# A change to a kernel

A Trainium2 kernel in raw Bass. Each change is traced through the code before it is run; then its result is given, and at the end why.

## The inputs

From the reference program:

~~~python
D_MODEL = 1024
BATCH = 1
SEQ = 512
DEPTH = 1
DEC_BATCH = 1
DEC_SEQ = 1024
PAST_LEN = 128
GRID_W = 64
N_ATTN_HEADS = 8
HEAD_DIM = 64
ATTN_WIDTH = N_ATTN_HEADS * HEAD_DIM
WIN_ROWS_MAX = 8
WIN_COLS = 16
CONV_WIDTH = D_MODEL - ATTN_WIDTH
CONV_GROUPS = 8
CONV_K = 31
IN_COLS = 3 * ATTN_WIDTH + 2 * CONV_WIDTH
N_EXPERTS = 16
EC_FACTOR = 2
D_EXPERT = 2816
N_MOD = 6
EPS = 1e-6
kernel_name = "hymba_na_conformer_ec_encoder"
_drawn_inputs = setup_inputs
def setup_inputs(seed: int = 0) -> dict:
    key = jax.random.key(seed)
    ks = jax.random.split(key, 24)
    f32 = jnp.float32
    nrm = lambda k, shape, s: (jax.random.normal(k, shape, f32) * s).astype(f32)
    return {
        "x_prompt": nrm(ks[0], (BATCH, SEQ, D_MODEL), 1.0),
        "x_sample": nrm(ks[1], (DEC_BATCH, DEC_SEQ, D_MODEL), 1.0),
        "c_prompt": nrm(ks[2], (BATCH, D_MODEL), 1.0),
        "c_sample": nrm(ks[3], (DEC_BATCH, D_MODEL), 1.0),
        "ada_w": nrm(ks[4], (D_MODEL, N_MOD * D_MODEL), 0.5 * D_MODEL ** -0.5),
        "ada_b": nrm(ks[5], (N_MOD * D_MODEL,), 0.01),
        "norm1_g": 1.0 + nrm(ks[6], (D_MODEL,), 0.01),
        "w_in": nrm(ks[7], (D_MODEL, IN_COLS), D_MODEL ** -0.5),
        "q_norm_g": 1.0 + nrm(ks[8], (HEAD_DIM,), 0.01),
        "k_norm_g": 1.0 + nrm(ks[9], (HEAD_DIM,), 0.01),
        "rpb": nrm(ks[10], (N_ATTN_HEADS, 2 * WIN_ROWS_MAX - 1, 2 * WIN_COLS - 1), 0.1),
        "conv_w": nrm(ks[11], (CONV_K, CONV_WIDTH), CONV_K ** -0.5),
        "conv_b": nrm(ks[12], (CONV_WIDTH,), 0.01),
        "conv_ln_g": 1.0 + nrm(ks[13], (CONV_WIDTH,), 0.01),
        "conv_ln_b": nrm(ks[14], (CONV_WIDTH,), 0.01),
        "w_out": nrm(ks[15], (D_MODEL, D_MODEL), D_MODEL ** -0.5),
        "norm2_g": 1.0 + nrm(ks[16], (D_MODEL,), 0.01),
        "w_router": nrm(ks[17], (D_MODEL, N_EXPERTS), D_MODEL ** -0.5),
        "w_gate": nrm(ks[18], (N_EXPERTS, D_MODEL, D_EXPERT), D_MODEL ** -0.5),
        "w_up": nrm(ks[19], (N_EXPERTS, D_MODEL, D_EXPERT), D_MODEL ** -0.5),
        "w_down": nrm(ks[20], (N_EXPERTS, D_EXPERT, D_MODEL), D_EXPERT ** -0.5),
    }
def setup_inputs(seed=0):
    import zlib
    import numpy as np
    out = dict(_drawn_inputs(seed))
    spreads = {}
    factors = {'ada_b': 6.957,
     'norm1_g': 8.0,
     'q_norm_g': 8.0,
     'k_norm_g': 8.0,
     'rpb': 8.0,
     'conv_b': 8.0,
     'conv_ln_g': 8.0,
     'conv_ln_b': 29.766,
     'norm2_g': 8.0}
    for name, (base, spread) in spreads.items():
        noise = np.random.default_rng([zlib.crc32(name.encode()), seed]).standard_normal(out[name].shape)
        drawn = base * np.exp(spread * noise) if base else spread * noise
        out[name] = jnp.asarray(drawn.astype(out[name].dtype))
    for name, factor in factors.items():
        out[name] = (out[name] * factor).astype(out[name].dtype)
    return out
~~~

## The kernel

This version passes the check below. Parts that the changes do not touch are left out, as marked.

~~~python
import itertools
from contextlib import ExitStack
import numpy as np
import concourse.bass as bass
from concourse import mybir
F32 = mybir.dt.float32
F32R = mybir.dt.float32r
U32 = mybir.dt.uint32
ALU = mybir.AluOpType
ACT = mybir.ActivationFunctionType
AX = mybir.AxisListType
P = 128
D = 1024
KD = D // P
PROMPT, SAMPLE = 512, 1024
# ... lines 16 to 18 left out
MODS = 6
HEADS, DH = 8, 64
# ... lines 21 to 24 left out
CONV_K = 31
PAD = CONV_K // 2
EXPERTS, FACTOR, FF = 16, 2, 2816
EPS = 1e-6
CAP_P = FACTOR * PROMPT // EXPERTS
CAP_S = FACTOR * SAMPLE // EXPERTS
CAP = CAP_P + CAP_S
# ... lines 32 to 39 left out
BIAS_COLS = 1024
# ... lines 41 to 51 left out
MIX_ORDER = list(range(PROMPT // P, TILES)) + list(range(PROMPT // P))
CHUNK_ORDER = [MIX_ORDER[4 * n] // 4 for n in range(TILES // 4)]
# ... lines 54 to 62 left out
def program(nc, A, outs):
# ... lines 64 to 71 left out
    ada_d = dram("ada_d", [2, MODS * D])
# ... lines 73 to 86 left out
    with g:
        ident = sb(g, "ident", [P, P])
# ... lines 89 to 94 left out
        modq = sb(g, "modq", [P, 2, 2, KD])
# ... lines 96 to 142 left out
H_ORDER = ([(0, 0), (1, 0), (2, 0), (3, 0), (0, 1), (1, 1), (2, 1), (3, 1), (0, 2), (1, 2), (2, 2), (3, 2)] +
# ... lines 144 to 167 left out
def front(nc, A, sem, sb, ps, ada_d, rows_of, x_d, qk_d, conv_d, v_d, vw_d,
# ... lines 169 to 197 left out
    LAST = NZ - 1
# ... lines 199 to 213 left out
    with ExitStack() as c:
# ... lines 215 to 297 left out
        def parts(store):
# ... lines 299 to 304 left out
        with nc.Block() as block:
# ... lines 306 to 309 left out
            def _(sp):
# ... lines 311 to 317 left out
                def load_aw(i):
                    sp.wait_ge(ada_half, i - PAIRS_K + 1 if i < PAIRS_K + HALF_SLOTS else i - HALF_SLOTS + 1)
                    m, half = divmod(i, 2)
# ... lines 321 to 412 left out
            def _(pe):
                done = [0]
                def fill(bank, count):
                    for _ in range(count):
                        pe.matmul(bank[:, 0:P], ident[:, :], ident[:, :], start=True, stop=True)
# ... lines 418 to 438 left out
                def ada(i):
                    m, half = divmod(i, 2)
# ... lines 441 to 582 left out
            def _(act):
# ... lines 584 to 593 left out
                def square_x(t):
# ... lines 595 to 598 left out
                    act.activation(st[:, 1, t:t + 1], st[:, 0, t:t + 1], ACT.Ln, bias=eps_col[:, :],
                                   scale=1.0 / D).then_inc(lnx_done, 1)
# ... lines 601 to 605 left out
                def modulate(k, n):
                    grp, cols = min(n, 1), chunk(n)
# ... lines 608 to 611 left out
                    act.activation(h_hi[:, k, cols], xhT[:, k, cols], ACT.Identity, bias=modv[:, grp, 0, k:k + 1],
                                   scale=a1[:, grp, k:k + 1]).then_inc(h_hi_ready, 1)
# ... lines 614 to 676 left out
                for s in range(NZ + 3):
# ... lines 678 to 680 left out
                    if s in FIRST_TAP:
# ... lines 682 to 685 left out
                        act.activation(acc[j % 2], u[j % 2][:, 0:AW], ACT.Identity, bias=convp[:, j, CONV_K:CONV_K + 1],
                                       scale=convp[:, j, 0:1]).then_inc(first_taps, 1)
# ... lines 688 to 708 left out
                    for job in jobs[s]:
                        kind, j, n = job
                        if kind in ("var", "ss"):
                            act.wait_ge(side_act, sum(s_act[:index[job] + 1]))
                            row, counter = (lnr, ln_r) if kind == "var" else (rr, qk_r)
                            act.activation(row[:, chunk(n)], row[:, chunk(n)], ACT.Exp, scale=-0.5).then_inc(counter, 1)
# ... lines 715 to 721 left out
                    for j in range(4):
                        if s == LN_STEP[j] + 1:
                            act.wait_ge(ln_norm, NCH * (j + 1))
                            act.activation(acc[j % 2], acc[j % 2], ACT.Silu, bias=convp[:, j, CONV_K + 2:CONV_K + 3],
                                           scale=convp[:, j, CONV_K + 1:CONV_K + 2]).then_inc(ln_out, 1)
# ... lines 727 to 741 left out
            def tap(dve, j, t):
# ... lines 743 to 747 left out
                dve.scalar_tensor_tensor(out=dst, in0=src, scalar=convp[:, j, t:t + 1], in1=dst,
                                         op0=ALU.mult, op1=ALU.add).then_inc(conv_taps, 1)
            @block.vector
            def _(dve):
                taps = 0
                def pair_rows(q):
# ... lines 754 to 756 left out
                    dve.tensor_tensor(ada_sb[:, q % 2, 0:P], psS[:, q % 2, 0:P], pair_bias[:, q * P:(q + 1) * P],
                                      ALU.add).then_inc(ada_row, 1)
                def pair_mods(q):
                    dve.wait_ge(ada_turned, q + 1)
                    turned, ks = pair_turned_at(q), slice(2 * q, 2 * q + 2)
                    dve.tensor_copy(modv[:, :, 0, ks], turned[:, 0:2, 0:2]).then_inc(mod_ready, 1)
                    for grp in range(2):
                        dve.scalar_tensor_tensor(out=a1[:, grp, ks], in0=turned[:, grp, 2:4], scalar=1.0, in1=vecs[:, ks],
                                                 op0=ALU.add, op1=ALU.mult).then_inc(mod_ready, 1)
                def ada_rows(m):
# ... lines 767 to 775 left out
                    dve.tensor_tensor(ada_sb[:, m % 2, :], rows_at(m), ada_b2[:, m, :], ALU.add).then_inc(ada_row, 1)
                def mod(m):
                    dve.wait_ge(ada_turned, MOD_TURN[m])
                    for grp in range(2):
                        if m == 3:
                            dve.tensor_copy(by_k(modv[:, grp, 2, :]), turned_at(m, grp)).then_inc(mod_ready, 1)
                        else:
                            dve.scalar_tensor_tensor(out=by_k(a2[:, grp, :]), in0=turned_at(m, grp), scalar=1.0,
                                                     in1=by_k(vecs[:, KD:2 * KD]), op0=ALU.add, op1=ALU.mult).then_inc(mod_ready, 1)
# ... lines 785 to 798 left out
                def normalise(t):
                    dve.wait_ge(r_done, t + 1)
                    dve.tensor_scalar(xt[:, t, :], xt[:, t, :], st[:, 3, t:t + 1], None, ALU.mult).then_inc(xn_ready, 1)
# ... lines 802 to 804 left out
                def low_part(k, n):
                    i, grp, cols = H_ORDER.index((k, n)) + 1, min(n, 1), chunk(n)
                    dve.wait_ge(h_hi_ready, i)
                    dve.tensor_scalar(xhT[:, k, cols], xhT[:, k, cols], a1[:, grp, k:k + 1], modv[:, grp, 0, k:k + 1],
                                      ALU.mult, ALU.add).then_inc(hm_ready, 1)
                    dve.wait_ge(hm_ready, i)
                    dve.tensor_tensor(h_lo[:, k, cols], xhT[:, k, cols], h_hi[:, k, cols].bitcast(F32),
                                      ALU.subtract).then_inc(h_lo_ready, 1)
# ... lines 813 to 859 left out
                for s in range(1, NZ + 3):
# ... lines 861 to 880 left out
                    for job in jobs[s]:
                        kind, j, n = job
                        if kind == "var":
                            dve.wait_ge(ln_r, NCH * j + n + 1)
                            dve.tensor_tensor(acc[j % 2][:, conv_cols(n)], acc[j % 2][:, conv_cols(n)], lnr[:, chunk(n)],
                                              ALU.mult).then_inc(ln_norm, 1)
                        elif kind == "ss":
# ... lines 888 to 892 left out
                            dve.tensor_tensor(out, out, r, ALU.mult).then_inc(qk_out, 1)
                    if s < NZ:
                        kind, j = Z_TILES[s]
                        if kind == "value":
# ... lines 897 to 904 left out
                            dve.tensor_tensor(u[j % 2][:, U_S + PAD:U_S + PAD + SAMPLE], p1, sg[:, PROMPT:TOKENS],
                                              ALU.mult).then_inc(z_dve, 1)
# ... lines 907 to 910 left out
    first = row * GRID_W + KEY_COL0[j]
# ... lines 912 to 922 left out
def attend(nc, A, sem, sb, ps, store_counts, qk_d, v_d, vw_d, ada_d, conv_d, ident, attn, bias_p, bias_s, qk0, v, conv, wo, mh, ml, gate1, wr, w_raw):
# ... lines 924 to 935 left out
    conv_loaded, gate_loaded, wr_loaded = sem(f"conv_loaded{CHUNK_ORDER[0]}"), sem("gate1_loaded"), sem("w_router_loaded")
# ... lines 937 to 939 left out
    with ExitStack() as c:
# ... lines 941 to 951 left out
        bias = sb(c, "bias", [P, 4, 3, BIAS_COLS])
# ... lines 953 to 967 left out
        with nc.Block() as block:
            @block.sync
            def _(sp):
# ... lines 971 to 975 left out
                def biases(h):
                    if h >= 6:
                        sp.wait_ge(s_biased, 2 * NB * 2)
                    sp.dma_start(bias[:, (h - 2) % 4], A["bias"][h]).then_inc(bias_loaded[(h - 2) % 4], 16)
# ... lines 980 to 997 left out
                for grp in range(2):
                    sp.dma_start(gate1[:, grp, :], ada_d[grp:grp + 1, 2 * D:3 * D].to_broadcast([P, D])).then_inc(gate_loaded, 16)
                sp.dma_start(wr[:, :], A["router"]).then_inc(wr_loaded, 16)
            @block.tensor
            def _(pe):
                def scores(i):
# ... lines 1004 to 1009 left out
                    lo = DH * (h % 2)
# ... lines 1011 to 1022 left out
                def fill(bank, count):
                    for _ in range(count):
                        pe.matmul(bank[:, 0:P], ident[:, :], ident[:, :], start=True, stop=True)
# ... lines 1026 to 1056 left out
            def _(dve):
                for u in range(PAIRS + 4):
                    if u < PAIRS:
# ... lines 1060 to 1066 left out
                        for i in (2 * u, 2 * u + 1):
# ... lines 1068 to 1070 left out
                            dve.tensor_tensor_reduce(out=sc[:, i % 2, 0:w], in0=psS[:, i % 4, 0:w],
                                                     in1=bias_of(h + i % 2, s, j), scale=-1.0, scalar=3e38,
                                                     op0=ALU.add, op1=ALU.min, accum_out=nm[:, i % 4:i % 4 + 1]).then_inc(s_biased, 1)
                    if 1 <= u < PAIRS + 1:
# ... lines 1075 to 1079 left out
                        for i in (e, e + 1):
                            dve.tensor_scalar(pr[:, i % PR, 0:w], pr[:, i % PR, 0:w], rs[:, i % 4:i % 4 + 1], None,
                                              ALU.mult).then_inc(p_scaled, 1)
# ... lines 1083 to 1090 left out
                    if u == PAIRS - 2:
                        dve.wait_ge(m_hi, 1)
                        dve.tensor_tensor(ml[:, 0, 4:8], conv[:, 0, :, 0:P], mh[:, 0, 4:8].bitcast(F32), ALU.subtract)
                    if u == PAIRS:
                        dve.wait_ge(m_hi, 2)
                        dve.tensor_tensor(ml[:, 0, 0:4], attn[:, :, FIRST], mh[:, 0, 0:4].bitcast(F32),
                                          ALU.subtract).then_inc(m_lo, 1)
                    if u in (PAIRS, PAIRS + 1):
                        k = u - PAIRS
                        dve.wait_ge(w_hi_ready, k + 1)
                        dve.tensor_tensor(wo[:, k, 1, :], w_raw[:, k, :], wo[:, k, 0, :].bitcast(F32),
                                          ALU.subtract).then_inc(w_lo_ready, 1)
            @block.scalar
            def _(act):
                def keep_turned(o):
# ... lines 1106 to 1109 left out
                    act.activation(pT[:, o % 2, 0:n, :, :].rearrange("p m w q -> p w m q"),
                                   psT[:, :, 0:n * P].rearrange("p w (m q) -> p w m q", q=P), ACT.Copy).then_inc(pT_out, 1)
                def w_hi(k):
                    act.wait_ge(w_loaded[k], 32)
                    act.activation(wo[:, k, 0, :], w_raw[:, k, :], ACT.Copy).then_inc(w_hi_ready, 1)
                for u in range(PAIRS + 2):
                    if u == PAIRS - 3:
                        act.wait_ge(conv_loaded, 16)
                        act.activation(mh[:, 0, 4:8], conv[:, 0, :, 0:P], ACT.Copy).then_inc(m_hi, 1)
                    if u == PAIRS:
                        act.wait_ge(o_out, PAIRS - COL_BLOCKS)
                        act.activation(mh[:, 0, 0:4], attn[:, :, FIRST], ACT.Copy).then_inc(m_hi, 1)
# ... lines 1122 to 1124 left out
                    if u < PAIRS:
                        w = ROW_SETS[unit(2 * u)[2]][3] * K_COLS
                        for i in (2 * u, 2 * u + 1):
# ... lines 1128 to 1132 left out
                            act.activation(pr[:, i % PR, 0:w], sc[:, i % 2, 0:w], ACT.Exp, bias=nm[:, i % 4:i % 4 + 1], scale=-1.0,
# ... lines 1134 to 1141 left out
def top_op(dve, vals, idxu, affT, n, top_v, top_i, top_d):
    r, op = divmod(n, TOP_OPS)
    sl8 = slice(8 * r, 8 * r + 8)
# ... lines 1145 to 1154 left out
def mix(nc, A, sem, sb, ps, rows_of, x_d, y_d, conv_d, xhat_d, ident, eps_col, modv, a2, affT, attn,
# ... lines 1156 to 1159 left out
    gate_loaded = sem("gate1_loaded")
# ... lines 1161 to 1172 left out
    with ExitStack() as c:
# ... lines 1174 to 1178 left out
        part = small[:, 416:416 + P]
        LAST = TILES - 1
        HALVES = (slice(0, D // 2), slice(D // 2, D))
# ... lines 1182 to 1189 left out
        with nc.Block() as block:
# ... lines 1191 to 1220 left out
            def _(pe):
                def fill(count):
                    for _ in range(count):
                        pe.matmul(psO[:, 2 * ((LAST - 1) % 2), 0:P], ident[:, :], ident[:, :], start=True, stop=True)
                def mix_part(s, n, ks):
                    for k in ks:
                        if s == 0 and n == 0:
                            pe.wait_ge(w_lo_ready, k + 1)
                        for i, (m, w) in enumerate(((mh, w_hi), (mh, w_lo), (ml, w_hi))):
# ... lines 1230 to 1233 left out
                def turn(t):
# ... lines 1235 to 1237 left out
                    for k in range(KD):
# ... lines 1239 to 1241 left out
                        mm = pe.transpose(psT[:, k // 4, (k % 4) * P:(k % 4 + 1) * P], xh[:, t % 2, k * P:(k + 1) * P], ident[:, :])
# ... lines 1243 to 1252 left out
                def logits(t):
# ... lines 1254 to 1256 left out
                    pe.matmul(psL[:, 0, 0:EXPERTS], part, fold, start=True, stop=True).then_inc(logit_done, 1)
                def turn_affinities(t):
# ... lines 1259 to 1261 left out
                    pe.transpose(psL[0:80, 1, 0:P], af[:, t % 2, :], ident[:, :]).then_inc(aff_t, 1)
# ... lines 1263 to 1268 left out
                for s in range(1, TILES + 1):
# ... lines 1270 to 1276 left out
                    if s == TILES:
                        pe.wait_ge(gated, LAST)
                        fill(7)
# ... lines 1280 to 1289 left out
                    if s == TILES:
                        fill(4)
                    logit_parts(s - 1)
                fill(1)
                logits(TILES - 1)
                fill(4)
                turn_affinities(TILES - 1)
            @block.scalar
            def _(act):
                def split(t):
# ... lines 1300 to 1304 left out
                    act.activation(mh[:, t % 2, 0:4], attn[:, :, at:at + P], ACT.Copy)
                    act.activation(mh[:, t % 2, 4:8], conv[:, t // 4, :, t % 4 * P:(t % 4 + 1) * P], ACT.Copy).then_inc(m_hi, 1)
                act.preload_act_table_set("natural_log_exp_and_others")
                for k in range(3, KD):
                    act.wait_ge(w_loaded[k], 32)
                    act.activation(w_hi[:, k, :], w_raw[:, k, :], ACT.Copy).then_inc(w_hi_ready, 1)
                def parts_out(t):
                    act.wait_ge(logit_done, 2 * t + 1)
                    act.activation(part, psL[:, 0, 256:256 + P], ACT.Copy).then_inc(part_out, 1)
                for s in range(TILES + 2):
                    if s >= 2:
                        parts_out(s - 2)
                    if s == TILES:
# ... lines 1318 to 1322 left out
                        act.activation(st[:, 1, LAST:LAST + 1], st[:, 0, LAST:LAST + 1], ACT.Ln, bias=st[:, 2, 1:2],
                                       scale=1.0 / D).then_inc(ln_done, 1)
                        act.wait_ge(ln_done, TILES + 1)
                        act.activation(st[:, 3, LAST:LAST + 1], st[:, 1, LAST:LAST + 1], ACT.Exp, scale=-0.5).then_inc(r_done, 1)
# ... lines 1327 to 1329 left out
                        act.activation(xh[:, LAST % 2, HALVES[1]], xt[:, LAST % XR, HALVES[1]], ACT.Copy,
                                       scale=st[:, 3, LAST:LAST + 1]).then_inc(xh_last, 1)
                    elif 1 <= s < TILES:
# ... lines 1333 to 1337 left out
                        act.activation(st[:, 1, t:t + 1], st[:, 0, t:t + 1], ACT.Ln, bias=eps_col[:, :],
                                       scale=1.0 / D).then_inc(ln_done, 1)
                        act.wait_ge(ln_done, t + 1)
                        act.activation(st[:, 3, t:t + 1], st[:, 1, t:t + 1], ACT.Exp, scale=-0.5).then_inc(r_done, 1)
                    if s >= 2:
# ... lines 1343 to 1346 left out
                        act.activation(ex[:, t % 2, :], psL[:, 0, 0:EXPERTS], ACT.Exp, bias=lg[:, 1, t % 2:t % 2 + 1],
# ... lines 1348 to 1350 left out
                    if 1 <= s < TILES + 1:
# ... lines 1352 to 1355 left out
                        for k in range(KD if t < LAST else HALF_TURNS):
                            m = act.activation(h2[:, t % 2, k, :], psT[:, k // 4, (k % 4) * P:(k % 4 + 1) * P], ACT.Identity,
                                               bias=modv[:, group(MIX_ORDER[t]), 2, k:k + 1],
                                               scale=a2[:, group(MIX_ORDER[t]), k:k + 1])
                        m.then_inc(h2_ready, 1)
                    if s == LAST:
# ... lines 1362 to 1365 left out
                        act.activation(st[:, 2, 1:2], st[:, 2, 0:1], ACT.Identity, bias=eps_col[:, :], scale=1.0 / D).then_inc(ln_done, 1)
            @block.vector
            def _(dve):
                def split(t):
                    at = MIX_ORDER[t] * P
                    dve.wait_ge(m_hi, t + 2)
                    dve.tensor_tensor(ml[:, t % 2, 0:4], attn[:, :, at:at + P], mh[:, t % 2, 0:4].bitcast(F32),
                                      ALU.subtract)
                    dve.tensor_tensor(ml[:, t % 2, 4:8], conv[:, t // 4, :, t % 4 * P:(t % 4 + 1) * P], mh[:, t % 2, 4:8].bitcast(F32),
                                      ALU.subtract).then_inc(m_lo, 1)
                for k in range(2, KD):
                    dve.wait_ge(w_hi_ready, k + 1)
                    dve.tensor_tensor(w_lo[:, k, :], w_raw[:, k, :], w_hi[:, k, :].bitcast(F32),
                                      ALU.subtract).then_inc(w_lo_ready, 1)
                dve.wait_ge(gate_loaded, 32)
# ... lines 1381 to 1384 left out
                def logits_back(t):
# ... lines 1386 to 1391 left out
                    dve.tensor_scalar(af[:, t % 2, at:at + EXPERTS], ex[:, t % 2, :], lg[:, 3, t % 2:t % 2 + 1], None,
                                      ALU.mult).then_inc(aff_ready, 1)
                def keep_affinities(t):
                    at, cols = 32 * routed_set(MIX_ORDER[t]), slice((t % 4) * P, (t % 4 + 1) * P)
# ... lines 1396 to 1405 left out
                def last_half(h):
                    dve.wait_ge(mixed, LAST + 1 + h)
                    dve.tensor_tensor(tg[:, HALVES[h]], psO[:, 2 * (LAST % 2) + h, :], gate1[:, group(MIX_ORDER[LAST]), HALVES[h]],
                                      ALU.mult).then_inc(gated, 1)
                    dve.wait_ge(gated, LAST + 1 + h)
                    x_half = xt[:, LAST % XR, HALVES[h]]
                    dve.tensor_tensor(x_half, x_half, tg[:, HALVES[h]], ALU.add).then_inc(x1_ready, 1)
                split(1)
                for s in range(1, TILES + 2):
                    if s == TILES:
                        last_half(1)
                    elif s < TILES:
# ... lines 1418 to 1422 left out
                        dve.tensor_tensor(tg, psO[:, 2 * (t % 2):2 * (t % 2) + 2, :].rearrange("p a b -> p (a b)"),
                                          gate1[:, group(MIX_ORDER[t]), :], ALU.mult).then_inc(gated, 1)
                        dve.wait_ge(gated, t + 1)
                        dve.tensor_tensor(xt[:, t % XR, :], xt[:, t % XR, :], tg, ALU.add).then_inc(x1_ready, 1)
# ... lines 1427 to 1433 left out
                    if s < TILES + 1:
                        t = s - 1
                        cols = slice(0, D) if t < LAST else HALVES[0]
# ... lines 1437 to 1440 left out
                        dve.tensor_scalar(xh[:, t % 2, cols], xt[:, t % XR, cols], st[:, 3, t:t + 1], None, ALU.mult).then_inc(xh_ready, 1)
# ... lines 1442 to 1450 left out
                    if s == TILES:
# ... lines 1452 to 1454 left out
                        for k in range(HALF_TURNS, KD):
                            m = dve.tensor_scalar(h2[:, t % 2, k, :], psT[:, k // 4, (k % 4) * P:(k % 4 + 1) * P],
                                                  a2[:, group(MIX_ORDER[t]), k:k + 1], modv[:, group(MIX_ORDER[t]), 2, k:k + 1],
                                                  ALU.mult, ALU.add)
                        m.then_inc(h2_ready, 1)
                    if s >= 2:
                        keep_affinities(s - 2)
                    top_ops(s, 2)
def experts(nc, A, sem, sb, ps, y_d, ada_d, xhat_d, ident, vecs, modq, affT, vals, idxu):
# ... lines 1464 to 1469 stand in the diff
    gate_loaded = sem("gate2_loaded")
    gu_loaded = [sem(f"w_gu_loaded{i}") for i in range(RING_GU)]
    dn_loaded = [sem(f"w_dn_loaded{i}") for i in range(RING_DN)]
    gu_hi, gu_lo = sem("w_gu_hi"), sem("w_gu_lo")
    dn_hi, dn_lo = sem("w_dn_hi"), sem("w_dn_lo")
    gu_done, dn_done = sem("gate_up_done"), sem("down_done")
    gu_low, gu_sum = sem("gate_up_low"), sem("gate_up_summed")
    silu_done, hid_done, hid_hi, hid_lo = sem("silu_done"), sem("hid_done"), sem("hid_hi"), sem("hid_lo")
# ... lines 1478 to 1480 left out
    x_turned, xs_ready, x_hi, x_lo = sem("x_turned"), sem("xe_staged"), sem("xe_hi"), sem("xe_lo")
# ... lines 1482 to 1486 left out
    GROUPS = CAP // 32
    W32 = D // SQ
    HALF = KD // 2
    FIRST_TURNS = KD + HALF
# ... lines 1491 to 1494 left out
    with ExitStack() as c:
        raw_gu = sb(c, "raw_gu", [P, RING_GU, 2, 2, KD * P])
        raw_dn = sb(c, "raw_dn", [P, RING_DN, 2, D])
        w_hi = sb(c, "w_gu_hi_part", [P, 2, 2, KD * P], F32R)
        w_lo = sb(c, "w_gu_lo_part", [P, 2, 2, KD * P], F32R)
        d_hi = sb(c, "w_dn_hi_part", [P, DS, D], F32R)
        d_lo = sb(c, "w_dn_lo_part", [P, DS, D], F32R)
        xg = sb(c, "xg", [P, 2 * D])
        xg_s, xg_p = xg[:, 0:D], xg[:, D:2 * D]
        x32 = xg[:, 0:GROUPS * W32].rearrange("p (j d) -> p j d", d=W32)
        xst = sb(c, "xst", [P, KD, CAP])
        spread_to = xst[:, :, :].rearrange("p k t -> p (k t)")[:, 0:SQ * P].rearrange("p (j t) -> p j t", t=P)
        xe = sb(c, "xe", [P, KD, 2, CAP], F32R)
        low = sb(c, "low", [P, 2, 2, CAP])
        gu = sb(c, "gu", [P, 2, 2, CAP])
        sl = sb(c, "sl", [P, 2, CAP])
        hid = sb(c, "hid", [P, 2, CAP])
        hs = sb(c, "hs", [P, HS, 2 * CAP], F32R)
        ye = sb(c, "ye", [P, D])
        yp = sb(c, "yp", [P, D])
        gate2 = sb(c, "gate2", [P, 2, D])
# ... lines 1516 to 1522 left out
        pidx = sb(c, "pidx", [CAP_P, EXPERTS])
# ... lines 1524 to 1526 left out
        psG = ps(c, "psG", [P, 4, 512])
        psY = ps(c, "psY", [P, 4, 512])
        def e_at(ap, e):
            return ap[bass.ds(e, 1)]
        w_gu = A["w_gu"]
        w_dn = A["w_down"].rearrange("e (c t p) d -> e c p t d", c=CHUNKS, t=2)
        with nc.Block() as block:
# ... lines 1534 to 1544 stand in the diff
                        sp.wait_ge(gu_lo, (e * CHUNKS + back + 1) * 4)
                    s = ci % RING_GU
                    sp.dma_start(raw_gu[:, s], e_at(w_gu, e)[0, ci]).then_inc(gu_loaded[s], 16)
                def load_dn(e, ci, first):
                    back = last_user(ci, RING_DN, CHUNKS)
                    if not (first and back < 0):
                        sp.wait_ge(dn_lo, (e * CHUNKS + back + 1) * 2)
                    s = ci % RING_DN
                    sp.dma_start(raw_dn[:, s], e_at(w_dn, e)[0, ci]).then_inc(dn_loaded[s], 16)
                def loads(e, first):
                    for ci in range(CHUNKS):
# ... lines 1556 to 1561 stand in the diff
                    loads(e, False)
            @block.tensor
            def _(pe):
                def fill(count):
# ... lines 1566 to 1585 stand in the diff
                    rank = 32 * j % P
                    n, ranks = (P, keep[:, 2, :]) if 32 * j < P else (CAP_P, pidx[:, :])
                    mm = pe.matmul(psY[:, 0, j * EXPERTS:(j + 1) * EXPERTS],
                                   spread_to[0:n, rank // 32, :], ranks, start=True, stop=True)
                mm.then_inc(flipped, 1)
                fill(5)
# ... lines 1592 to 1625 stand in the diff
                            mm = pe.matmul(bank[:, 0:CAP], wl, xe[:, k, 0, :], start=False, stop=(k == KD - 1),
                                           skip_group_check=True)
                    mm.then_inc(gu_done, 1)
                def down(e, i, first):
                    n = e * FT + i
                    pe.wait_ge(dn_lo, n + 1)
                    pe.wait_ge(hid_lo, n + 1)
                    if i == 0:
                        if first:
                            pe.wait_ge(merged, 7)
# ... lines 1636 to 1659 left out
            def _(pool):
                def gather_first():
                    pool.wait_ge(sel_ready, 1)
                    pool.indirect_dma_start(out=xg_p[0:CAP_P, :], out_offset=None, in_=xhat_d,
                                            in_offset=bass.IndirectOffsetOnAxis(ap=isel[0:CAP_P, 0:1], axis=0)).then_inc(g_loaded_p, 16)
# ... lines 1665 to 1672 left out
                def scatter(e):
                    pool.wait_ge(y_scaled, 4 * e + 2)
                    pool.sem_inc(pool_steps)
                    pool.indirect_dma_start(out=y_d[1], out_offset=bass.IndirectOffsetOnAxis(ap=inow[:, GROUPS + 1:GROUPS + 2], axis=0),
                                            in_=ye[:, :], in_offset=None, compute_op=ALU.add).then_inc(y_sent_s, 16)
                    pool.wait_ge(y_scaled, 4 * e + 4)
                    pool.sem_inc(pool_steps)
                    pool.indirect_dma_start(out=y_d[0], out_offset=bass.IndirectOffsetOnAxis(ap=inow[0:CAP_P, GROUPS:GROUPS + 1], axis=0),
                                            in_=yp[0:CAP_P, :], in_offset=None, compute_op=ALU.add).then_inc(y_sent_p, 16)
# ... lines 1682 to 1687 left out
                pool.memset(yp[CAP_P:P, :], 0.0).then_inc(xp_rest, 1)
                pool.wait_ge(xp_rest, 3)
                pool.tensor_copy(spread_to[:, :, :].rearrange("p j (q t) -> p j q t", t=32),
                                 ident[:, :].rearrange("p (j t) -> p j t", t=32).unsqueeze(2).to_broadcast([P, SQ, SQ, 32])).then_inc(xp_rest, 1)
                pool.wait_ge(xp_rest, 4)
                gather_first()
                pool.wait_ge(merged, 7)
# ... lines 1695 to 1709 left out
            def splits(e, i, last):
                if i + AHEAD < FT:
                    return e, i + AHEAD
                return None if last else (e + 1, i + AHEAD - FT)
            @block.scalar
            def _(act):
                def stage(e, k):
                    if k == 0:
                        act.wait_ge(x_turned, GROUPS * e + FIRST_TURNS)
                    for grp, cols in ((1, slice(0, P)), (0, slice(P, CAP))):
                        m = act.activation(xst[:, k, cols], xst[:, k, cols], ACT.Identity,
                                           bias=modq[:, grp, 0, k:k + 1], scale=modq[:, grp, 1, k:k + 1])
                    m.then_inc(xs_ready, 1)
                def hi(e, i, m):
                    ci = i // 2
                    s = ci % RING_GU
                    per = len(range(s, CHUNKS, RING_GU))
                    if m == 0 and i % 2 == 0:
                        act.wait_ge(gu_loaded[s], (e * per + ci // RING_GU + 1) * 16)
                    act.activation(w_hi[:, i % 2, m], raw_gu[:, s, m, i % 2], ACT.Copy).then_inc(gu_hi, 1)
                def hi_down(e, i, first):
                    ci = i // 2
                    s = ci % RING_DN
                    per = len(range(s, CHUNKS, RING_DN))
                    if i % 2 == 0:
                        act.wait_ge(dn_loaded[s], (e * per + ci // RING_DN + 1) * 16)
# ... lines 1736 to 1738 left out
                    act.activation(d_hi[:, i % DS], raw_dn[:, s, i % 2], ACT.Copy).then_inc(dn_hi, 1)
                def xsplit(e):
                    act.wait_ge(xs_ready, KD * (e + 1))
                    act.activation(xe[:, :, 0, :], xst[:, :, :], ACT.Copy).then_inc(x_hi, 1)
                def yhalf(e):
                    act.wait_ge(pool_steps, 3 * e + 1)
                    act.wait_ge(dn_done, (e + 1) * FT)
                    act.activation(yp[0:CAP_P, :], psY[CAP_P:P, 2:4, :].rearrange("p a b -> p (a b)"), ACT.Copy).then_inc(y_half, 1)
                def step(e, i, first, last):
# ... lines 1748 to 1751 left out
                    act.activation(low[:, a], psG[:, 2 * a:2 * a + 2, CAP:2 * CAP], ACT.Copy).then_inc(gu_low, 1)
# ... lines 1753 to 1766 left out
                    act.activation(hs[:, i % HS, 0:CAP], hid[:, a, :], ACT.Copy).then_inc(hid_hi, 1)
# ... lines 1768 to 1776 left out
                        if i == 0 and not first:
                            yhalf(e - 1)
                        step(e, i, first, last)
                for i in range(AHEAD):
                    for m in range(2):
                        hi(0, i, m)
                act.wait_ge(g_loaded_s, 16)
                for ks in (slice(0, HALF), slice(HALF, KD)):
# ... lines 1785 to 1799 stand in the diff
            @block.vector
            def _(dve):
                for n in range(TOP_OPS * EARLY_ROUNDS, TOP_OPS * ROUNDS):
                    top_op(dve, vals, idxu, affT, n, top_v, top_i, top_d)
                dve.tensor_copy(idxf[:, :], idxu[:, :]).then_inc(idx_f, 1)
                dve.wait_ge(tT_done, 2)
                dve.tensor_copy(top[:, :, :], psG[:, 0:2, 0:80]).then_inc(merged, 1)
                dve.wait_ge(merged, 1)
                dve.wait_ge(xp_rest, 3)
                dve.tensor_copy(gsel[0:CAP_P, 0:EXPERTS], psG[0:CAP_P, 3, 0:EXPERTS])
                dve.tensor_copy(isel[0:CAP_P, 0:EXPERTS], psG[0:CAP_P, 3, EXPERTS:2 * EXPERTS]).then_inc(sel_ready, 1)
                dve.tensor_copy(pidx[:, :], psG[0:CAP_P, 3, EXPERTS:2 * EXPERTS])
                first, second = top[:, :, 32:48], psG[:, 2, 0:2 * EXPERTS].rearrange("p (a e) -> p a e", a=2)
# ... lines 1813 to 1815 left out
                dve.tensor_scalar(keep[:, 1, :], second[:, 1, :], float(SAMPLE // 2), None, ALU.add).then_inc(merged, 1)
                dve.wait_ge(merged, 2)
                dve.tensor_tensor(keep[:, 2, :], first[:, 1, :], keep[:, 1, :], ALU.subtract).then_inc(merged, 1)
                dve.wait_ge(merged, 3)
                dve.tensor_tensor(keep[:, 2, :], keep[:, 2, :], keep[:, 0, :], ALU.mult).then_inc(merged, 1)
                dve.wait_ge(merged, 4)
                dve.tensor_tensor(keep[:, 1, :], keep[:, 1, :], keep[:, 2, :], ALU.add).then_inc(merged, 1)
                dve.wait_ge(merged, 5)
                dve.tensor_scalar(iall[:, :], keep[:, 1, :], float(PROMPT), None, ALU.add)
                dve.tensor_copy(isel[:, 32:48], keep[:, 1, :]).then_inc(sel_ready, 1)
                dve.tensor_scalar(keep[:, 2, :], keep[:, 1, :], float(PROMPT), None, ALU.add).then_inc(merged, 1)
                def rows_to_gather():
                    dve.wait_ge(flipped, 2)
                    dve.tensor_scalar(irow[:, :].rearrange("p (e j) -> p j e", j=GROUPS),
                                      psY[:, 0, 0:GROUPS * EXPERTS].rearrange("p (j e) -> p j e", j=GROUPS),
                                      float(SQ), vecs[:, 3 * KD:3 * KD + 1], ALU.mult, ALU.add).then_inc(merged, 1)
                def lo(e, i, m):
                    dve.wait_ge(gu_hi, 2 * (e * FT + i) + m + 1)
                    dve.tensor_tensor(w_lo[:, i % 2, m], raw_gu[:, (i // 2) % RING_GU, m, i % 2],
                                      w_hi[:, i % 2, m].bitcast(F32), ALU.subtract).then_inc(gu_lo, 1)
                def lo_down(e, i):
                    dve.wait_ge(dn_hi, e * FT + i + 1)
# ... lines 1838 to 1844 stand in the diff
                    dve.tensor_copy(gnow[:, 0:1], gsel[:, bass.ds(e, 1)])
                    dve.tensor_copy(gnow[:, 1:2], gsel[:, bass.ds(e + 32, 1)]).then_inc(y_scaled, 1)
                    dve.wait_ge(y_scaled, 4 * e + 1)
                    dve.wait_ge(dn_done, (e + 1) * FT)
                    dve.scalar_tensor_tensor(out=ye[:, :], in0=psY[:, 0:2, :].rearrange("p a b -> p (a b)"), scalar=gnow[:, 1:2],
                                             in1=gate2[:, 1, :], op0=ALU.mult, op1=ALU.mult).then_inc(y_scaled, 1)
                    dve.wait_ge(y_half, e + 1)
                    dve.tensor_tensor(yp[0:CAP_P, :], psY[0:CAP_P, 2:4, :].rearrange("p a b -> p (a b)"), yp[0:CAP_P, :],
                                      ALU.add).then_inc(y_scaled, 1)
                    dve.wait_ge(y_scaled, 4 * e + 3)
                    dve.scalar_tensor_tensor(out=yp[0:CAP_P, :], in0=yp[0:CAP_P, :], scalar=gnow[0:CAP_P, 0:1],
                                             in1=gate2[0:CAP_P, 0, :], op0=ALU.mult, op1=ALU.mult).then_inc(y_scaled, 1)
                def step(e, i, first, last):
# ... lines 1858 to 1863 left out
                    dve.tensor_tensor(gu[:, a], psG[:, 2 * a:2 * a + 2, 0:CAP], low[:, a], ALU.add).then_inc(gu_sum, 1)
                    if nxt and i < FT - 1:
                        lo(*nxt, 0)
# ... lines 1867 to 1870 left out
                    dve.tensor_tensor(hid[:, a, :], sl[:, a, :], gu[:, a, 1, :], ALU.mult).then_inc(hid_done, 1)
                    if nxt and i < FT - 1:
                        lo(*nxt, 1)
                    dve.wait_ge(hid_hi, n + 1)
                    part = hs[:, i % HS]
                    dve.tensor_tensor(part[:, CAP:CAP + CAP_P], hid[:, a, P:CAP], part[:, P:CAP].bitcast(F32), ALU.subtract)
                    dve.tensor_tensor(part[:, CAP + CAP_P:2 * CAP], hid[:, a, 0:P], part[:, 0:P].bitcast(F32),
                                      ALU.subtract).then_inc(hid_lo, 1)
                    lo_down(e, i)
                    j = squared_in(i)
                    if j is not None and not last:
                        if j == 0:
                            dve.wait_ge(g_loaded_s, 16 * GROUPS * (e + 1) + 16)
                        dve.transpose(xst[:, :, 32 * j:32 * j + 32], x32[:, j, :].rearrange("p (b i) -> p b i", i=32)).then_inc(x_turned, 1)
                    if nxt and i == FT - 1:
                        lo(*nxt, 0)
                        lo(*nxt, 1)
# ... lines 1888 to 1917 stand in the diff
_OUTS = [((1, PROMPT, D), "float32"), ((1, SAMPLE, D), "float32")]
def bias_layout(rpb):
    padded = np.concatenate([rpb.reshape(HEADS, -1), np.full((HEADS, 1), NEG, rpb.dtype)], axis=1)
    off = rpb.shape[1] * rpb.shape[2]
    where = np.full((P, 3, BIAS_COLS), off, np.int64)
    for t0, qr0, kr0, rows, grid_rows, at in ROW_SETS:
        for j in (0, 1, 3):
            for q in range(P):
# ... lines 1926 to 1933 left out
def lay_out(inputs):
# ... lines 1935 to 1950 left out
    later = b.reshape(MODS, 4, D // 4)[AHEAD_MODS:].transpose(1, 0, 2).reshape(4, -1)
    a["ada_bias"] = np.ascontiguousarray(np.concatenate([ahead, later], axis=1))
    a["ident"] = np.eye(P, dtype=np.float32)
# ... lines 1954 to 1960 left out
    a["bias"] = bias_layout(np.asarray(inputs["rpb"]))
    gu = np.empty((EXPERTS, CHUNKS, P, 2, 2, KD, P), np.float32)
    for m, n in enumerate(("w_gate", "w_up")):
# ... lines 1964 to 1967 left out
def kernel(**inputs):
# ... lines 1969 to 1975 left out
    outs = [nc.dram_tensor(f"out_{i}", s, mybir.dt.from_np(np.dtype(d)), kind="ExternalOutput").ap()
            for i, (s, d) in enumerate(_OUTS)]
# ... lines 1978 to 1980 left out
~~~

## The check

Each version is built for the chip and then run in the instruction-level simulator with its race detector on. The run must end, and the outputs must be finite and agree with the reference within bounds. A version can fail by a data race, a semaphore race, a deadlock, NaN or inf, wrong values, a read of memory that it has not written, or a refusal by the build. The simulator fills memory that was never written with NaN and refuses most reads of bytes that still belong to an earlier tile.

## Change 1, to the kernel above

~~~diff
--- before.py
+++ after.py
@@ -1464,6 +1464,9 @@
     RING_GU, RING_DN = 3, 3
     HS, DS = 4, 3
     AHEAD, BEHIND = 2, 2
+    PARTS = 4
+    def part_of(part):
+        return range(part * KD // PARTS, (part + 1) * KD // PARTS)
     top_v, top_i, top_d = sem("top_vals"), sem("top_idx"), sem("top_drop")
     idx_f, tT_done, sel_ready = sem("idx_float"), sem("top_turned"), sem("sel_ready")
     flipped, merged = sem("second_half_flipped"), sem("halves_merged")
@@ -1534,11 +1537,9 @@
             @block.sync
             def _(sp):
                 sp.dma_start(flip[:, :], A["flip"]).then_inc(gate_loaded, 16)
-                for grp in range(2):
-                    sp.dma_start(gate2[:, grp, :], ada_d[grp:grp + 1, 5 * D:6 * D].to_broadcast([P, D])).then_inc(gate_loaded, 16)
                 def load_gu(e, ci, first):
                     back = last_user(ci, RING_GU, CHUNKS)
-                    if first and ci == RING_GU:
+                    if first and ci == RING_GU - 1:
                         sp.wait_ge(g_loaded_p, 16)
                         sp.wait_ge(g_loaded_s, 16)
                     if not (first and back < 0):
@@ -1556,6 +1557,10 @@
                         load_gu(e, ci, first)
                         if ci >= 1:
                             load_dn(e, ci - 1, first)
+                        if first and ci == RING_GU - 1:
+                            for grp in range(2):
+                                sp.dma_start(gate2[:, grp, :], ada_d[grp:grp + 1, 5 * D:6 * D].to_broadcast([P, D])).then_inc(
+                                    gate_loaded, 16)
                     load_dn(e, CHUNKS - 1, first)
                 loads(0, True)
                 with sp.Fori(1, EXPERTS) as e:
@@ -1566,20 +1571,21 @@
                     for _ in range(count):
                         pe.matmul(psY[:, 1, 0:P], ident[:, :], ident[:, :], start=True, stop=True)
                 pe.wait_ge(top_v, ROUNDS - 2)
-                fill(12)
+                fill(11)
                 pe.wait_ge(top_v, ROUNDS)
                 own = slice(CAP_S - CAP_P, CAP_S)
                 pe.transpose(psG[:, 0, 0:80], vals[:, :], ident[0:80, 0:80])
                 pe.transpose(psG[0:CAP_P, 3, 0:EXPERTS], vals[0:EXPERTS, own], ident[0:EXPERTS, 0:EXPERTS]).then_inc(tT_done, 1)
+                fill(4)
                 pe.wait_ge(idx_f, 1)
                 pe.transpose(psG[:, 1, 0:80], idxf[:, :], ident[0:80, 0:80])
                 pe.transpose(psG[0:CAP_P, 3, EXPERTS:2 * EXPERTS], idxf[0:EXPERTS, own],
                              ident[0:EXPERTS, 0:EXPERTS]).then_inc(tT_done, 1)
-                pe.wait_ge(gate_loaded, 48)
+                pe.wait_ge(gate_loaded, 16)
                 fill(1)
                 pe.wait_ge(merged, 1)
                 pe.matmul(psG[:, 2, 0:2 * EXPERTS], flip[:, :], top[:, :, 64:80], start=True, stop=True).then_inc(flipped, 1)
-                fill(3)
+                fill(5)
                 pe.wait_ge(merged, 6)
                 pe.wait_ge(xp_rest, 4)
                 for j in range(GROUPS):
@@ -1592,34 +1598,34 @@
                 pe.wait_ge(sel_ready, 2)
                 pe.wait_ge(xp_rest, 3)
                 pe.wait_ge(merged, 7)
-                fill(5)
+                fill(2)
                 pe.wait_ge(merged, 8)
                 for k in range(KD):
-                    mm = pe.transpose(psG[:, 2 + k // 4, (k % 4) * P:(k % 4 + 1) * P], yp[:, k * P:(k + 1) * P], ident[:, :])
+                    mm = pe.transpose(psG[:, k // 4, (k % 4) * P:(k % 4 + 1) * P], yp[:, k * P:(k + 1) * P], ident[:, :])
                 mm.then_inc(x_turned, HALF)
                 for k in range(KD):
                     if k % HALF == 0:
                         pe.wait_ge(s_sorted, k // HALF + 1)
-                    mm = pe.transpose(psG[:, k // 4, (k % 4) * P:(k % 4 + 1) * P], ye[:, k * P:(k + 1) * P], ident[:, :])
+                    mm = pe.transpose(psG[:, 2 + k // 4, (k % 4) * P:(k % 4 + 1) * P], ye[:, k * P:(k + 1) * P], ident[:, :])
                     if k % HALF == HALF - 1:
                         mm.then_inc(x_turned, HALF)
                 fill(4)
-                pe.wait_ge(merged, 9)
-                fill(4)
+                pe.wait_ge(merged, 10)
+                fill(3)
                 def gate_up(e, i, first, last):
                     a = i % 2
                     n = e * FT + i
                     if i == 0 and not first:
-                        pe.wait_ge(x_lo, e + 2)
+                        pe.wait_ge(x_lo, e + PARTS)
                     if not (first and i < 2):
                         pe.wait_ge(gu_sum, n - 1)
-                    halves = 2 if first and i == 0 else 1
-                    for half, m in itertools.product(range(halves), range(2)):
-                        if halves == 2 and m == 0:
-                            pe.wait_ge(x_lo, half + 1)
+                    parts = PARTS if first and i == 0 else 1
+                    for part, m in itertools.product(range(parts), range(2)):
+                        if parts == PARTS and m == 0:
+                            pe.wait_ge(x_lo, part + 1)
                         pe.wait_ge(gu_lo, 2 * n + m + 1)
                         bank = psG[:, 2 * a + m]
-                        for k in range(half * KD // halves, (half + 1) * KD // halves):
+                        for k in range(part * KD // parts, (part + 1) * KD // parts):
                             wh, wl = (w[:, a, m, k * P:(k + 1) * P] for w in (w_hi, w_lo))
                             pe.matmul(bank[:, 0:2 * CAP], wh, xe[:, k, :, :].rearrange("p a b -> p (a b)"), start=(k == 0), stop=False,
                                       skip_group_check=True)
@@ -1785,15 +1791,19 @@
                     act.activation(ye[:, :].rearrange("p (b q i) -> p b q i", q=SQ, i=32)[:, ks], square_cols(xg_s)[:, ks],
                                    ACT.Copy).then_inc(s_sorted, 1)
                 act.wait_ge(x_turned, 2 * HALF)
-                for k in range(HALF):
-                    m = act.activation(xst[:, k, 0:P], psG[:, k // 4, (k % 4) * P:(k % 4 + 1) * P], ACT.Identity,
-                                       bias=modq[:, 1, 0, k:k + 1], scale=modq[:, 1, 1, k:k + 1])
-                m.then_inc(xs_ready, KD)
-                act.wait_ge(merged, 9)
-                act.wait_ge(xs_ready, KD)
-                act.activation(xe[:, 0:HALF, 0, :], xst[:, 0:HALF, :], ACT.Copy).then_inc(x_hi, 1)
-                act.wait_ge(merged, 10)
-                act.activation(xe[:, HALF:KD, 0, :], xst[:, HALF:KD, :], ACT.Copy).then_inc(x_hi, 1)
+                for part in range(PARTS // 2):
+                    for k in part_of(part):
+                        m = act.activation(xst[:, k, 0:P], psG[:, 2 + k // 4, (k % 4) * P:(k % 4 + 1) * P], ACT.Identity,
+                                           bias=modq[:, 1, 0, k:k + 1], scale=modq[:, 1, 1, k:k + 1])
+                    m.then_inc(xs_ready, KD // 2)
+                    act.wait_ge(merged, 9)
+                    act.wait_ge(xs_ready, KD // 2 * (part + 1))
+                    ks = slice(part_of(part)[0], part_of(part)[-1] + 1)
+                    act.activation(xe[:, ks, 0, :], xst[:, ks, :], ACT.Copy).then_inc(x_hi, 1)
+                for part in range(PARTS // 2, PARTS):
+                    act.wait_ge(merged, 9 + part)
+                    ks = slice(part_of(part)[0], part_of(part)[-1] + 1)
+                    act.activation(xe[:, ks, 0, :], xst[:, ks, :], ACT.Copy).then_inc(x_hi, 1)
                 for e in range(EXPERTS):
                     expert(e, e == 0, e == EXPERTS - 1)
                 yhalf(EXPERTS - 1)
@@ -1838,7 +1848,7 @@
                     dve.tensor_tensor(d_lo[:, i % DS], raw_dn[:, (i // 2) % RING_DN, i % 2],
                                       d_hi[:, i % DS].bitcast(F32), ALU.subtract).then_inc(dn_lo, 1)
                 def xsplit(e):
-                    dve.wait_ge(x_hi, e + 2)
+                    dve.wait_ge(x_hi, e + PARTS)
                     dve.tensor_tensor(xe[:, :, 1, :], xst[:, :, :], xe[:, :, 0, :].bitcast(F32), ALU.subtract).then_inc(x_lo, 1)
                 def y_out(e):
                     dve.wait_ge(pool_steps, 3 * e + 1)
@@ -1888,30 +1898,42 @@
                 def expert(e, first, last):
                     for i in range(FT):
                         if i == 0 and not first:
+                            if e == 1:
+                                dve.wait_ge(gate_loaded, 48)
                             y_out(e - 1)
                         step(e, i, first, last)
                 dve.wait_ge(sel_ready, 2)
-                dve.wait_ge(gate_loaded, 48)
-                for i in range(AHEAD):
-                    for m in range(2):
-                        lo(0, i, m)
+                lo(0, 0, 0)
+                lo(0, 0, 1)
                 rows_to_gather()
                 dve.wait_ge(g_loaded_p, 16)
                 dve.tensor_copy(yp[0:CAP_P, :].rearrange("p (b q i) -> p b q i", q=SQ, i=32),
                                 square_cols(xg_p[0:CAP_P, :])).then_inc(merged, 1)
                 dve.wait_ge(x_turned, 4)
+                def sample_part(part):
+                    for k in part_of(part):
+                        m = dve.tensor_scalar(xst[:, k, 0:P], psG[:, 2 + k // 4, (k % 4) * P:(k % 4 + 1) * P],
+                                              modq[:, 1, 1, k:k + 1], modq[:, 1, 0, k:k + 1], ALU.mult, ALU.add)
+                    m.then_inc(merged, 1)
+                def lo_part(part):
+                    ks = slice(part_of(part)[0], part_of(part)[-1] + 1)
+                    dve.wait_ge(x_hi, part + 1)
+                    dve.tensor_tensor(xe[:, ks, 1, :], xst[:, ks, :], xe[:, ks, 0, :].bitcast(F32), ALU.subtract).then_inc(x_lo, 1)
                 for k in range(KD):
-                    m = dve.tensor_scalar(xst[:, k, P:CAP], psG[:, 2 + k // 4, (k % 4) * P:(k % 4) * P + CAP_P],
+                    m = dve.tensor_scalar(xst[:, k, P:CAP], psG[:, k // 4, (k % 4) * P:(k % 4) * P + CAP_P],
                                           modq[:, 0, 1, k:k + 1], modq[:, 0, 0, k:k + 1], ALU.mult, ALU.add)
-                m.then_inc(merged, 1)
+                    if k % HALF == HALF - 1:
+                        m.then_inc(merged, 1)
                 dve.wait_ge(x_turned, 3 * HALF)
-                for k in range(HALF, KD):
-                    m = dve.tensor_scalar(xst[:, k, 0:P], psG[:, k // 4, (k % 4) * P:(k % 4 + 1) * P],
-                                          modq[:, 1, 1, k:k + 1], modq[:, 1, 0, k:k + 1], ALU.mult, ALU.add)
-                m.then_inc(merged, 1)
-                for half, ks in enumerate((slice(0, HALF), slice(HALF, KD))):
-                    dve.wait_ge(x_hi, half + 1)
-                    dve.tensor_tensor(xe[:, ks, 1, :], xst[:, ks, :], xe[:, ks, 0, :].bitcast(F32), ALU.subtract).then_inc(x_lo, 1)
+                sample_part(2)
+                lo_part(0)
+                sample_part(3)
+                lo_part(1)
+                lo_part(2)
+                lo_part(3)
+                for i in range(1, AHEAD):
+                    for m in range(2):
+                        lo(0, i, m)
                 for e in range(EXPERTS):
                     expert(e, e == 0, e == EXPERTS - 1)
                 y_out(EXPERTS - 1)
~~~

### Trace

1. Hunks in order.
 - Setup: `PARTS = 4`; `part_of(part)` gives k pairs {0,1}, {2,3}, {4,5}, {6,7}.
 - SP: gate2 loads (`gate_loaded`) leave the start. The gather wait moves from ci 3 to ci 2, and gate2 follows the ci 2 loads.
 - PE: fill counts change (psY bank 1). The `gate_loaded` wait goes from 48 to 16. Prompt transposes move to psG banks 0-1 and sample transposes to banks 2-3. The wait is `merged` 10. `gate_up` runs in four parts on `x_lo`.
 - ACT: sample k 0..3 and the hi copies run in parts (`xs_ready`, `x_hi`, `merged`).
 - DVE: `xsplit` count; `gate_loaded` 48 moves to e == 1; `lo(0,1,*)` comes later; prompt and sample reads swap banks; `merged` goes up to 12 and `x_lo` up to 4.

2. Can the PE wait `gate_loaded` 16 be met by pieces of gate2 instead of flip? The flip DMA is issued first and gives 16. The gate2 DMAs follow `load_gu(0, 2, True)`, which waits `g_loaded_p` 16 and `g_loaded_s` 16. The sample gather is in `gather_first()`, behind the pool's `pool.wait_ge(sel_ready, 2)`. `sel_ready` 2 is DVE's `isel[:, 32:48]` copy, behind `flipped` 1. The PE produces both `flipped` increments after its `gate_loaded` wait. So gate2 is issued only after that wait has passed, and 16 can only mean flip. The DMA page says only the full 16 means landed, and that is what is awaited.

3. Who guards gate2 now? Its reader is `y_out`, as `gate2[:, 1, :]` and `gate2[0:CAP_P, 0, :]`. The first call is `y_out(0)`, at e == 1, i == 0, just after `dve.wait_ge(gate_loaded, 48)`. 16 + 16 + 16 = 48 needs all three DMAs complete, so sharing the semaphore does no harm. The DVE loop is a Python `range`, so `e == 1` is a plain comparison.

4. Does the earlier SP wait close a cycle? Before it, SP issues gu chunks 0 and 1 and dn chunk 0. The gathers need the top rounds, `sel_ready` and PE work. After `sel_ready` 2 DVE runs `lo(0,0,0)` and `lo(0,0,1)`, needing `gu_hi` 1 and 2, from chunk 0. ACT runs four `hi` calls, i = 0 and 1, both with ci = 0. Nothing before the gathers needs chunk 2 or gate2. No cycle. `load_gu(0,3)` then waits `gu_lo` 4, which `lo(0,1,1)` supplies after the parts; expert 0's start needs only chunks already issued.

5. Are old psG contents finished before the transposes overwrite them? Bank 0 and 1 (`top` copy) are read by `merged` 1. Bank 3 is read by the `gsel`, `isel`, `pidx` copies and bank 2 by the `second` reads, all on DVE well before it increments `merged` to 8. PE waits `merged` 8 before the first prompt transpose. The left-out lines 1813-1815 lie before `merged` 2 in DVE order. The overwrites are ordered.

6. Can two engines meet in one bank during the swap? PE writes prompt into banks 0 (k 0..3) and 1 (k 4..7), then `x_turned` 4. DVE reads banks 0 and 1 after 4, while PE writes 2 and 3. After `x_turned` 8, bank 2 is complete and ACT reads k 0..3 at `2 + k // 4` = 2, while PE still writes bank 3. After 12, DVE reads k 4..7 in bank 3. ACT and DVE never share a bank. Fills use psY bank 1, and `rows_to_gather` reads psY bank 0.

7. Does `gate_up(0,0)` enter banks 0 and 1 too early? PE waits `merged` 10. The counts are: 8 is the yp copy, 9 prompt k = 3, 10 prompt k = 7. The last read of bank 1 carries 10, so both banks are free. `gate_up(0,1)` uses banks 2 and 3; before it PE has passed `x_lo` 4 in part 3 of `gate_up(0,0)`. `x_lo` 4 needs `x_hi` 4, hence `merged` 12 (DVE's last bank 3 read) and ACT's bank 2 reads. That closes banks 2 and 3.

8. Do the part counts agree across engines?
 - ACT part 0: k 0, 1 staged, `xs_ready` 4; waits `merged` 9, `xs_ready` 4; `x_hi` 1.
 - ACT part 1: k 2, 3, `xs_ready` 8, `merged` 9 covers prompt k 0..3; `x_hi` 2.
 - ACT part 2: waits `merged` 11, which is `sample_part(2)`; prompt k 4..7 has 10. `x_hi` 3.
 - ACT part 3: waits 12, `sample_part(3)`; `x_hi` 4.
 - DVE order: 9, 10, 11, then `lo_part(0)` on `x_hi` 1, then 12, then `lo_part(1)`, `(2)`, `(3)` on 2, 3, 4.

 ACT's `x_hi` 1 needs `x_turned` 8 and `merged` 9 only, both earlier. PE supplies `x_turned` 12 without any wait on `merged` 9 or above. No engine waits on something behind itself.

9. Is a same-engine read after write exposed? The VectorE page says the drain does not make that safe. `lo_part(2)` reads `xst` that DVE wrote, but it waits `x_hi` 3, which ACT gives after `merged` 11; the last part goes through `merged` 12 likewise. Parts 0 and 1 read prompt columns through `merged` 9. ACT rereads its own staging after `xs_ready`. `lo_part` reads `xe[:, ks, 0, :]` after the same `x_hi`. All are covered by semaphores.

10. Can PE read `xe` before it is whole? Part p waits `x_lo` p + 1, given after `xe[:, ks, 1, :]`, which itself follows the hi copy. Parts not yet ready are other k slices. `start=(k == 0)` falls only in part 0; m = 0 and m = 1 accumulate in banks 0 and 1, so neither clears the other's bits. The `gu_done` increment stands outside the loop: one per call.

11. Later experts: `x_lo` and `x_hi` begin at 4 instead of 2. For expert 1, one whole split gives 5 = e + `PARTS`, on PE and DVE alike. `xs_ready` still starts at 2 x 4 = 8, so `KD * (e + 1)` = 16 stands; expert 15 gives 19 and 128. `x_turned` still starts at 12 = `FIRST_TURNS`.

12. Is `spread_to`, which aliases the first 512 columns of `xst`, overwritten while in use? PE's spread matmuls finish before `flipped` 2; DVE's `xst` writes follow `x_turned` 4, later on PE, and ACT's follow 8. Ordered.

13. The late `lo(0,1,*)` gives `gu_lo` 3 and 4; `gate_up(0,1)` waits exactly those. `w_hi[:, 1]` was filled by ACT beforehand. Its reuse for i = 3 rests on left-out lines of ACT's step, not altered here. New operands are the old instruction forms on PSUM with VectorE or ScalarE and SBUF scalars; sizes do not grow. Left-out pool lines after `merged` 7 and ACT step lines could hold a wait on a changed count; nothing printed shows one.

14. Weighing: no printed fault. The riskiest new access is `gate_up(0,1)` overwriting banks 2 and 3, just read by two engines; `pe.wait_ge(x_lo, part + 1)` in part 3 closes it. The next riskiest, the shared `gate_loaded`, is closed by the `g_loaded_s` wait. The forecast is that the version passes.

Verdict before the run: it passes the check (chance of passing: 90 in 100).

### Result

The version passed the check. It also gave the right result on a Trainium2 chip.

## Why change 1 passed

A near version failed with a data race:

~~~text
PsumBankConflict: PSUM bank conflict (core 0): PE WRITE(psG) and the earlier Activation READ(psG) both use PSUM bank 0, partitions 0-31, and nothing orders them: the earlier instruction is Activation instruction #594 and engine PE is only synchronized with Activation instructions through #592.
Prior Instruction I-24497 : ACT Activation out=[dt.float32@xst_set+576:[[1536, 128], [1, 128]]] in=[dt.float32@psG_set+384:[[2048, 128], [1, 128]], dt.float32@modq_set+19:[[32, 128], [1, 1]], dt.float32@modq_set+27:[[32, 128], [1, 1]], 0] func=ActivationFunctionType.Identity  update:S[xe_staged]+=4
[cut]
~~~

From that version to this one:

~~~diff
--- before.py
+++ after.py
@@ -1602,10 +1602,10 @@
                 pe.wait_ge(merged, 8)
                 for k in range(KD):
-                    mm = pe.transpose(psG[:, 2 + k // 4, (k % 4) * P:(k % 4 + 1) * P], yp[:, k * P:(k + 1) * P], ident[:, :])
+                    mm = pe.transpose(psG[:, k // 4, (k % 4) * P:(k % 4 + 1) * P], yp[:, k * P:(k + 1) * P], ident[:, :])
                 mm.then_inc(x_turned, HALF)
                 for k in range(KD):
                     if k % HALF == 0:
                         pe.wait_ge(s_sorted, k // HALF + 1)
-                    mm = pe.transpose(psG[:, k // 4, (k % 4) * P:(k % 4 + 1) * P], ye[:, k * P:(k + 1) * P], ident[:, :])
+                    mm = pe.transpose(psG[:, 2 + k // 4, (k % 4) * P:(k % 4 + 1) * P], ye[:, k * P:(k + 1) * P], ident[:, :])
                     if k % HALF == HALF - 1:
                         mm.then_inc(x_turned, HALF)
@@ -1794,5 +1794,5 @@
                 for part in range(PARTS // 2):
                     for k in part_of(part):
-                        m = act.activation(xst[:, k, 0:P], psG[:, k // 4, (k % 4) * P:(k % 4 + 1) * P], ACT.Identity,
+                        m = act.activation(xst[:, k, 0:P], psG[:, 2 + k // 4, (k % 4) * P:(k % 4 + 1) * P], ACT.Identity,
                                            bias=modq[:, 1, 0, k:k + 1], scale=modq[:, 1, 1, k:k + 1])
                     m.then_inc(xs_ready, KD // 2)
@@ -1913,5 +1913,5 @@
                 def sample_part(part):
                     for k in part_of(part):
-                        m = dve.tensor_scalar(xst[:, k, 0:P], psG[:, k // 4, (k % 4) * P:(k % 4 + 1) * P],
+                        m = dve.tensor_scalar(xst[:, k, 0:P], psG[:, 2 + k // 4, (k % 4) * P:(k % 4 + 1) * P],
                                               modq[:, 1, 1, k:k + 1], modq[:, 1, 0, k:k + 1], ALU.mult, ALU.add)
                     m.then_inc(merged, 1)
@@ -1921,5 +1921,5 @@
                     dve.tensor_tensor(xe[:, ks, 1, :], xst[:, ks, :], xe[:, ks, 0, :].bitcast(F32), ALU.subtract).then_inc(x_lo, 1)
                 for k in range(KD):
-                    m = dve.tensor_scalar(xst[:, k, P:CAP], psG[:, 2 + k // 4, (k % 4) * P:(k % 4) * P + CAP_P],
+                    m = dve.tensor_scalar(xst[:, k, P:CAP], psG[:, k // 4, (k % 4) * P:(k % 4) * P + CAP_P],
                                           modq[:, 0, 1, k:k + 1], modq[:, 0, 0, k:k + 1], ALU.mult, ALU.add)
                     if k % HALF == HALF - 1:
~~~

The weak place is `gate_up(0, 0)`, which now starts as soon as `x_lo` reaches 1 while later parts are still being staged. It writes `psG` banks 0 and 1 (`bank = psG[:, 2 * a + m]`, a = 0). In this version those banks hold the prompt transposes. Their only reader is DVE, whose last read gives `merged` 10, and `pe.wait_ge(merged, 10)` stands before it. The sample transposes sit in banks 2 and 3, first overwritten by `gate_up(0, 1)`. PE reaches that only after `x_lo` 4, which follows ACT's and DVE's last reads there.

The near version had the sample in banks 0 and 1. `x_lo` 1 follows `x_hi` 1, ACT's copy of part 0 (likely #592). Part 1's reads of k = 2 and 3 come after it. The message names #594: `psG_set+384` is k = 3 in bank 0, with `xe_staged` += 4, the end of part 1. No wait ordered it before PE's write. There `sample_part(3)`, reading bank 1 after `lo_part(0)`, was likely exposed too (not run).

The rule is from the PSUM page: two engines must be kept apart by bank × quadrant; the message applies it.

The trace in hindsight. The forecast was right. Step 7 decided it, with step 8's counts: `merged` 10 frees banks 0 and 1, and `x_lo` 4 frees banks 2 and 3. Step 14 ranks the bank 2 and 3 overwrite first; the near run broke at bank 0, which step 7 had closed for this version. Steps 2 and 4 rest partly on left-out Pool lines for where `g_loaded_s` is incremented, step 5 on left-out lines 1813-1815, and step 13 on left-out Pool and ACT lines. The pass settles those doubts for the simulator's check; the correct chip result is a separate run.

To carry over. When a consumer is split so that its first part starts early, check which PSUM banks that first part writes, and that every engine's last read of those banks, later parts' staging included, comes before the wait that starts it.
